# A change to a kernel

A Trainium2 kernel in Tile. Each change is traced through the code before it is run; then its result is given, and at the end why.

## The inputs

From the reference program:

~~~python
D_MODEL = 2048
BATCH = 1
SEQ = 512
DEPTH = 1
DEC_BATCH = 8
DEC_SEQ = 4
PAST_LEN = 4096
PAGE_SIZE = 128
D_MIX = D_MODEL
W_A = D_MIX // 2
W_B = D_MIX - W_A
HGRN_EXPAND = 128
H_A = W_A // HGRN_EXPAND
DK = HGRN_EXPAND
DV = W_A // H_A
CONV_W = 3
N_META = 16
CHUNK = 64
EPS = 1e-6
F_FLOOR = 1e-30
SPLITS = (W_A, W_A, W_A, W_A, W_B, W_B, W_B, W_B)
D_IN = sum(SPLITS)
kernel_name = "hymba_hgrn2_shortconv_decode_step"
_drawn_inputs = setup_inputs
def setup_inputs(seed: int = 0) -> dict:
    key = jax.random.key(seed)
    ks = jax.random.split(key, 12)
    f32 = jnp.float32
    return {
        "x_prompt": jax.random.normal(ks[0], (BATCH, SEQ, D_MODEL), f32),
        "x_sample": jax.random.normal(ks[1], (DEC_BATCH, DEC_SEQ, D_MODEL), f32),
        "state_hgrn": 0.5 * jax.random.normal(ks[2], (DEPTH, DEC_BATCH, H_A, DK, DV), f32),
        "state_conv": jax.random.normal(ks[3], (DEPTH, DEC_BATCH, CONV_W - 1, W_B), f32),
        "meta_tokens": jax.random.normal(ks[4], (N_META, D_MODEL), f32),
        "w_in": jax.random.normal(ks[5], (DEPTH, D_MODEL, D_IN), f32) * D_MODEL ** -0.5,
        "conv_w": jax.random.normal(ks[6], (DEPTH, CONV_W, W_B), f32) * CONV_W ** -0.5,
        "lb_param": 0.5 * jax.random.normal(ks[7], (DEPTH, H_A * DK), f32),
        "hgrn_norm_w": 1.0 + 0.02 * jax.random.normal(ks[8], (DEPTH, DV), f32),
        "w_out": jax.random.normal(ks[9], (DEPTH, D_MIX, D_MODEL), f32) * D_MIX ** -0.5,
        "pre_norm_w": 1.0 + 0.02 * jax.random.normal(ks[10], (DEPTH, D_MODEL), f32),
        "post_norm_w": 1.0 + 0.02 * jax.random.normal(ks[11], (DEPTH, D_MODEL), f32),
    }
def setup_inputs(seed=0):
    import zlib
    import numpy as np
    out = dict(_drawn_inputs(seed))
    spreads = {}
    factors = {}
    for name, (base, spread) in spreads.items():
        noise = np.random.default_rng([zlib.crc32(name.encode()), seed]).standard_normal(out[name].shape)
        drawn = base * np.exp(spread * noise) if base else spread * noise
        out[name] = __import__('jax').numpy.asarray(drawn.astype(out[name].dtype))
    for name, factor in factors.items():
        out[name] = (out[name] * factor).astype(out[name].dtype)
    return out
~~~

## The kernel

This version passes the check below. Parts that the changes do not touch are left out, as marked.

~~~python
from contextlib import ExitStack
import concourse.bass as bass
import concourse.tile as tile
from concourse import mybir
from concourse.masks import make_identity
from concourse._compat import with_exitstack
F32 = mybir.dt.float32
F32R = mybir.dt.float32r
F16 = mybir.dt.float16
BF16 = mybir.dt.bfloat16
I32 = mybir.dt.int32
U8 = mybir.dt.uint8
# ... lines 13 to 16 left out
P = 128
D = 2048
KT = D // P
SEQ = 512
NM = 16
NB = 8
TS = 4
NS = NB * TS
H = 8
LS = NM
L0 = NM + NS
TOK = NM + NS + SEQ
NOUT = NS + SEQ
W = SEQ // 2
MS = SEQ
EPS = 1e-6
FLOOR = 1e-30
KC = 8
TH = TOK // 2
LEVELS = (1, 2, 4, 8, 16, 32, 64)
KI = (0, 2, 1, 3)
# ... lines 38 to 43 stand in the diff
class _InOrder:
    def __init__(self, tc, eng):
        self.tc, self.eng = tc, eng
    def __getattr__(self, name):
        op = getattr(self.eng, name)
        return lambda *a, **k: self.tc.keep_in_program_order(op(*a, **k))
@with_exitstack
def hymba_kernel(
    ctx: ExitStack,
    tc: tile.TileContext,
    x_prompt, x_sample, state_hgrn, state_conv, meta_tokens, w_in, conv_w, lb_param,
    hgrn_norm_w, w_out, pre_norm_w, post_norm_w, masks, bmask,
    y_prompt, y_sample, ns_hgrn_p, ns_conv_p, ns_hgrn_s, ns_conv_s,
):
    nc = tc.nc
    V, A, G, T = (_InOrder(tc, e) for e in (nc.vector, nc.scalar, nc.gpsimd, nc.tensor))
    const = ctx.enter_context(tc.tile_pool(name="const", bufs=1))
    wpool = ctx.enter_context(tc.tile_pool(name="wpool", bufs=1))
    mixp = ctx.enter_context(tc.tile_pool(name="mixp", bufs=1))
    ps_mm = ctx.enter_context(tc.tile_pool(name="ps_mm", bufs=3, space=PSUM))
    mid = ExitStack()
    ps_lv = mid.enter_context(tc.tile_pool(name="ps_lv", bufs=2, space=PSUM))
    ps_o = mid.enter_context(tc.tile_pool(name="ps_o", bufs=1, space=PSUM))
# ... lines 67 to 73 stand in the diff
    flat = big[:, 0:KT * NOUT]
    spare = big[:, KT * NOUT:KT * TOK]
# ... lines 76 to 85 stand in the diff
    xs = xr.tile([48, D], F32, name="xs")
    xp = [xr.tile([P, D], F32, name=f"xp{i}") for i in range(4)]
    ident = const.tile([P, P], F32, name="ident")
    make_identity(nc, ident)
    turned = xr.tile([L0, 72], F32, name="turned")
    for a, hf in enumerate((1, 0, 1)):
# ... lines 92 to 94 left out
    epst = const.tile([P, 1], F32, name="epst")
    V.memset(epst, EPS)
    mask = const.tile([P, 8, W], U8, name="mask")
    bm = const.tile([3 * NS, NB], F32, name="bm")
    cst = const.tile([P, 8, 18], F32, name="cst")
# ... lines 100 to 104 left out
    units = [(g * 1024 + i * P) for i in range(H) for pr in PAIRS for g in pr[0:2]]
    NP = len(units) // 2
    raws = {}
    ws = {}
    sws = {}
    wts = {}
    def wide(t):
# ... lines 112 to 119 stand in the diff
        raws[p, key] = raw
    def load_pair(p):
        if p < NP:
            for key in ("11", "21", "22", "12"):
                load_w(p, key)
        elif p < NP + 4:
            load_to(2 * (p - NP) + 2)
    nld = npr = 0
    def load_to(n):
# ... lines 129 to 135 stand in the diff
                raws.setdefault(nld, []).append(raw)
            nld += 1
    def prep_to(n):
        nonlocal npr
        load_to(n)
# ... lines 141 to 148 stand in the diff
            raws.pop(npr)
            npr += 1
    nc.scalar.dma_start(xs[0:NM], meta_tokens)
    nc.scalar.dma_start(xs[NM:L0], x_sample.rearrange("b t d -> (b t) d"))
    nc.sync.dma_start(wpr, pre_norm_w[0].rearrange("(r c) -> r c", c=P))
    nc.sync.dma_start(xp[0], x_prompt[0, 0:P])
# ... lines 155 to 165 left out
    par = const.tile([P, P], F32, name="par")
    wpre = par[:, 0:16]
    lb = par[:, 32:40]
    oml = par[:, 40:48]
# ... lines 170 to 172 left out
    A.activation(par[:, 127:128], epst, AF.Sqrt)
    warm = ps_mm.tile([P, SEQ], F32, name="warm", tag="mm")
    def keep_busy(n, at=ident):
        for _ in range(n):
            T.matmul(warm[:, 0:P], at, ident, start=True, stop=True)
    pt = ps_o.tile([P, SEQ], F32, name="pt_pre", tag="o")
    def cw(j, c):
# ... lines 180 to 193 stand in the diff
        V.tensor_scalar(dst.bitcast(I32), src.bitcast(I32), 1, None, op0=ALU.logical_shift_right)
        V.tensor_scalar(dst.bitcast(I32), dst.bitcast(I32), -1.0, magic, op0=ALU.mult, op1=ALU.add)
        V.tensor_scalar(dst.bitcast(I32), dst.bitcast(I32), EXP, None, op0=ALU.bitwise_and)
    def scale_of_tokens():
        t = par[:, 116:117]
        T.transpose(pt[:, 0:16], wpr, ident[0:16, 0:16])
        V.tensor_copy(wpre, pt[:, 0:16])
        V.tensor_reduce(t, wpre, axis=AX.X, op=ALU.max, apply_absolute_value=True)
        V.tensor_tensor(t, t, t, op=ALU.mult)
        T.transpose(pt[0:1, 128:256], t, ident)
        m = par[0:1, 117:118]
        V.tensor_reduce(m, pt[0:1, 128:256], axis=AX.X, op=ALU.max)
        T.matmul(pt[:, 256:257], ones[0:1, :], m, start=True, stop=True)
        power(sxk[:, 0:1], pt[:, 256:257], float(0x5F3759DF + (8 << 23)))
# ... lines 208 to 274 stand in the diff
    def finish_side():
        while side["gen"] is not None:
            if next(side["gen"], 0) == 0:
                side["gen"] = None
    def tick():
        side["n"] += 1
        if side["gen"] is not None and side["n"] % side["every"] == 0:
            if next(side["gen"], 0) == 0:
                side["gen"] = None
    def mmk(o, w, x, k, off, first, last, onto=False):
        xh, xl = (t[:, k, off:TH] for t in x)
        T.matmul(o, w[:, 0, k, :], xh, start=first, stop=False, skip_group_check=onto)
        T.matmul(o, w[:, 0, k, :], xl, start=False, stop=False, skip_group_check=onto)
        T.matmul(o, w[:, 1, k, :], xh, start=False, stop=last, skip_group_check=onto)
    def mmtile(name, off):
        return ps_mm.tile([P, SEQ], F32, name=name, tag="mm")[:, 0:TH - off]
# ... lines 291 to 302 stand in the diff
            V.scalar_tensor_tensor(dst, o, c[:, 2:3], add, op0=ALU.mult, op1=ALU.subtract)
# ... lines 304 to 320 stand in the diff
                    sink(i, hf, o, None)
            for key in ("11", "12", "21", "22"):
                ws.pop((p, key))
            return
        aa = mmtile(f"ma{p}", off)
        cc = mmtile(f"mc{p}", off)
        dd = mmtile(f"md{p}", off)
        m1, q, t = (ev.tile([P, TH], F32, name=f"{t}_{p}", tag=t)[:, 0:n] for t in ("e1", "e2", "e3"))
        plan = (
            ("11", "b11", aa, True, lambda: put(p, 0, m1, aa)),
            ("s1", "t1", cc, True, lambda: put(p, 0, t, cc)),
            ("s2", "t2", aa, False, lambda: put(p, 0, q, aa)),
            ("12", "b21", dd, True, lambda: sink(0, 0, dd, m1)),
            ("s3", "t3", aa, False, lambda: sink(1, 1, aa, t)),
            ("s4", "b22", cc, False, lambda: sink(0, 1, cc, q)),
# ... lines 336 to 342 stand in the diff
    def norm_x(x, n, i):
        s0, z, r = rst[:n, 0, i:i + 1], rst[:n, 1, i:i + 1], rst[:n, 2, i:i + 1]
        A.activation(junk1[:n], x[:, 0:D // 2], AF.Square, accum_out=ssp[:n, i, 0:1])
        V.scalar_tensor_tensor(junk2[:n], x[:, D // 2:D], 1.0, x[:, D // 2:D], op0=ALU.mult,
                               op1=ALU.mult, accum_out=ssp[:n, i, 1:2])
        V.tensor_tensor(s0, ssp[:n, i, 0:1], ssp[:n, i, 1:2], op=ALU.add)
        A.activation(r, s0, AF.Sqrt, bias=epst[0:n], scale=1.0 / D)
        V.tensor_scalar(z, s0, -0.5 / D, -0.5 * EPS, op0=ALU.mult, op1=ALU.add)
        V.reciprocal(r, r)
        V.scalar_tensor_tensor(z, r, z, r, op0=ALU.mult, op1=ALU.mult)
        V.scalar_tensor_tensor(r, z, 1.5, r, op0=ALU.add, op1=ALU.mult)
        for c in range(2):
            c = slice(c * D // 2, (c + 1) * D // 2)
            (G if i > 2 else V).tensor_scalar(x[:, c], x[:, c], r, None, op0=ALU.mult)
    def turn_x(hf, k):
        pool, tag = ((ps_tr, "tr"), (ps_lv, "lv"))[k % 2]
        ps = pool.tile([P, SEQ], F32, name=f"xt{hf}_{k}", tag=tag)
        ks = slice(k * P, (k + 1) * P)
        T.transpose(ps[:, 0:48], xs[:, ks], turned[:, 24 * hf:24 * hf + 48])
        for b in range(2):
            T.transpose(ps[:, 48 + b * P:48 + (b + 1) * P], xp[2 * hf + b][:, ks], ident)
        A.activation(bf[:, hf, k, :], ps[:, 24:24 + TH], AF.Copy, scale=wsc[:, k:k + 1])
        if k % 2:
            n = f"b{1 + k // KC}{1 + hf}"
            kk = slice((k - 1) % KC, (k - 1) % KC + 2)
            h, l = xop(n)
            G.tensor_copy(h[:, kk], bf[:, hf, k - 1:k + 1])
            V.tensor_tensor(l[:, kk], bf[:, hf, k - 1:k + 1], h[:, kk], op=ALU.subtract)
    def t_steps():
        b11, b21, b12_, b22 = (bf[:, hf, KC * j:KC * j + KC] for hf in range(2) for j in range(2))
        def do(n, dst, a, b, op, eng, sign, c):
            c = slice(4 * c, 4 * c + 4)
            d = dst[:, c].rearrange("p k t -> p (k t)")
            h, l = (t[:, c].rearrange("p k t -> p (k t)") for t in xop(n))
            eng.tensor_tensor(d, a[:, c].rearrange("p k t -> p (k t)"), b[:, c].rearrange("p k t -> p (k t)"), op=op)
            A.activation(h, d, AF.Copy, scale=sign)
            V.scalar_tensor_tensor(l, d, sign, h, op0=ALU.mult, op1=ALU.subtract)
        for args in (("t1", b11, b11, b12_, ALU.subtract, G, 1.0), ("t3", b12_, b22, b12_, ALU.subtract, G, 1.0),
                     ("t2", b22, b22, b11, ALU.add, V, -1.0), ("t4", b21, b22, b21, ALU.subtract, V, 1.0)):
            for c in range(2):
                yield lambda args=args, c=c: do(*args, c)
    scale_of_tokens()
    norm_x(xs, 48, 0)
    norm_x(xp[0], P, 1)
    squares(0, ("11",))
    norm_x(xp[1], P, 2)
    squares(0, ("12",))
    keep_busy(4, raws[0, "12"][:, 0, :])
# ... lines 391 to 397 stand in the diff
        xn = f"b{1 + k // KC}{1 + hf}"
        mmk(o, ws[0, f"{a}{1 + k // KC}"], xop(xn), k % KC, 0, k == 0, k == KT - 1)
    LAG = 4
    def second(j):
        if j < 2:
            squares(0, (("21",), ("22",))[j])
        elif j == 2:
# ... lines 405 to 414 stand in the diff
        11: lambda: second(3),
        14: lambda: second(4),
    }
    for k in range(KT + LAG):
        if k < KT:
# ... lines 420 to 429 left out
    maskf = wpool.tile([P, 8, P], F32, name="maskf", tag="raw", bufs=6)
    scr = wpool.tile([NB * 2, 1024], F32, name="scr", tag="raw", bufs=6)
    nc.sync.dma_start(maskf, masks)
    nc.sync.dma_start(scr, state_conv[0].rearrange("b j c -> (b j) c"))
    load_pair(2)
    steps1 = prep_steps(1)
# ... lines 436 to 442 stand in the diff
    V, A, G, T = nc.vector, nc.scalar, nc.gpsimd, nc.tensor
    lbm = const.tile([P, 8], F32, name="lbm")
    lbe = const.tile([P, 8], F32, name="lbe")
    V.tensor_tensor(lbm, lb, lb, op=ALU.max)
    V.tensor_tensor(lbm, lb, lbm, op=ALU.subtract)
    A.activation(lbe, lbm, AF.Sigmoid)
    A.activation(lbm, lbm, AF.Sigmoid, scale=-1.0)
    V.reciprocal(lbm, lbm)
    V.tensor_tensor(lbe, lbe, lbm, op=ALU.mult)
    V.reciprocal(lbm, lbe)
    V.tensor_tensor(lbe, lbe, lbm, op=ALU.mult)
    V.tensor_tensor(lb, lbe, lbe, op=ALU.subtract)
    V.tensor_scalar(oml, lb, -1.0, 1.0, op0=ALU.mult, op1=ALU.add)
    V.tensor_copy(mask[:, :, 0:P], maskf)
    V.tensor_copy(mask[:, :, P:W], maskf)
    cbuf = const.tile([P, 8, 16], F32, name="cbuf")
# ... lines 459 to 465 left out
    ev = xin.enter_context(tc.tile_pool(name="ev", bufs=1, side="right"))
    work = att.enter_context(tc.tile_pool(name="work", bufs=1))
# ... lines 468 to 475 left out
    A.activation(q_m, ident[:, 0:1].to_broadcast([P, 320]), AF.Copy, scale=0.0)
# ... lines 477 to 480 left out
    def tl(name, n, bufs=1, p=P, dt=F32, pool=None):
        return (pool or work).tile([p, n], dt, name=name, tag=name, bufs=bufs)
# ... lines 483 to 487 left out
    def spread(t, n, m):
        return t.rearrange("p two (n o) -> p n two o", o=1).to_broadcast([P, n, 2, m])
    def sequence(t, hf, off, ms, q_order=False):
        e, od = (W, 0) if q_order else (0, W)
        n = 3 if off == 0 else 2
        m = t[:, ms:ms + 16 * n].rearrange("p (g h r) -> p g h r", h=2, r=8)[:, :, hf, :]
        r = t[:, od + P * hf:od + P * hf + P]
        yield m, slice(0, 8 * n), 8
        yield t[:, e + P * hf:e + P * hf + P], slice(8 * n, 8 * n + P), None
        yield r[:, ::-1], slice(8 * n + P, 8 * n + 2 * P), None
    def put_sequence(p, i, t, hf, off, ms, o, add, q_order=False):
        for d, c, r in sequence(t, hf, off, ms, q_order):
# ... lines 500 to 502 left out
            put(p, i, d, cut(o), cut(add) if add is not None else None)
    def two(t):
        return t.rearrange("p (h t) -> p h t", h=2)
    def head(h, p0, first=None):
        f = tl("f", 640)
        vt = tl("vt", 624)
        def fi(i, hf, o, add):
            put_sequence(p0, i, (f, vt)[i], hf, 0, MS, o, add)
        if first:
            fi(0, 0, first[0], None)
            fi(1, 0, first[1], None)
            o = mmtile("mm0_3", 0)
            for k in range(KT):
                if k % 4 == 0:
                    next(steps1)()
                plain(o, "2", 1, k)
                if k == 2:
                    fi(0, 1, first[2], None)
            for key in ("11", "12", "21", "22"):
                ws.pop((0, key))
# ... lines 523 to 525 left out
        A.copy(
            vt[:, MS + L0:624].rearrange("p (r t) -> p r t", r=2),
            vt[:, MS + NM:MS + L0].rearrange("p (o t) -> p o t", o=1).to_broadcast([P, 2, NS]),
# ... lines 529 to 531 left out
        def qz(i, hf, o, add):
            nonlocal q
            if i == 0:
                if q is None:
# ... lines 536 to 538 left out
            else:
                put(p0 + 1, i, two(g)[:, hf], o, add)
                zs = ev.tile([P, TH - 8], F32, name="zs", tag="xt")
                A.activation(zs, two(g)[:, hf], AF.Sigmoid)
                V.tensor_tensor(two(g)[:, hf], two(g)[:, hf], zs, op=ALU.mult)
        pair(p0 + 1, 8, qz, t_steps() if first else ())
        kb = tl("kb", 640)
        fu, ku = f[:, 0:MS + L0], kb[:, 0:MS + L0]
        A.activation(ku, fu, AF.Sigmoid, scale=-1.0)
# ... lines 548 to 558 stand in the diff
        v = tl("v", SEQ)
        A.copy(v, vps)
        yield
        vps2 = ps_tr.tile([P, SEQ], F32, name="vps2", tag="tr")
        T.transpose(vps2[0:NM, 0:P], vt[:, MS:MS + NM], ident)
        T.transpose(vps2[0:3 * NS, P:2 * P], vt[:, MS + NM:624], ident)
        vm, vs = spare[0:NM, 0:P], spare[0:NS, P:2 * P]
        vh = tl("vh", P, p=3 * NS, dt=F32R)
        A.copy(vm, vps2[0:NM, 0:P])
        A.copy(vs, vps2[0:NS, P:2 * P])
        A.copy(vh, vps2[0:3 * NS, P:2 * P])
        V.tensor_tensor(vh[NS:2 * NS], vps2[NS:2 * NS, P:2 * P], vh[NS:2 * NS].bitcast(F32),
                        op=ALU.subtract)
        def sums(a, b, n, shaped, tag):
            pd = work.tile([P, n], F32, name="pd", tag=tag, bufs=2 if tag == "kc" else 1)
            hl = awide.tile([P, NB * P], F32R, name="vbd", tag="vbd")
            hi, lo = hl[:, 0:n], hl[:, n:2 * n]
            V.tensor_tensor(shaped(pd), a, b, op=ALU.mult)
            A.copy(hi, pd)
            V.tensor_tensor(lo, pd, hi.bitcast(F32), op=ALU.subtract)
            yield
            ps = ps_lv.tile([P, SEQ], F32, name="lv0", tag="lv")
            T.matmul(ps[:, 0:n], ones_r, hi, start=True, stop=False)
            T.matmul(ps[:, 0:n], ones_r, lo, start=False, stop=True)
            return ps
        def level_s(li, m):
            pss = ps_tr.tile([P, SEQ], F32, name="lvs", tag="tr")[0:NS, 0:NS]
            T.matmul(pss, kb[:, MS + NM:MS + L0], q[:, MS:MS + NS], start=True, stop=True)
# ... lines 587 to 594 left out
        ps = yield from sums(swap(kb)[:, ::-1, :], swap(q), SEQ, swap, "kt")
        V.copy_predicated(
            a_t[:, 0:SEQ].rearrange("p (r c) -> p r c", c=P),
            mask[:, 0, 0:P].rearrange("p (o c) -> p o c", o=1).to_broadcast([P, 4, P]),
            ps.rearrange("p (r c) -> p r c", c=P),
# ... lines 600 to 609 left out
        def split_states(r):
            hl = awide.tile([P, NB * P], F32R, name="vbd", tag="vbd")
            src = s0[:, 4 * r:4 * r + 4, :].rearrange("p b v -> p (b v)")
            A.copy(hl[:, 0:SEQ], src)
            V.tensor_tensor(hl[:, SEQ:2 * SEQ], src, hl[:, 0:SEQ].bitcast(F32), op=ALU.subtract)
            s0r.append(hl)
        def old_states(r):
            hl = s0r[r]
            ps = ps_tr.tile([P, SEQ], F32, name="pss", tag="tr")
            for i in range(2):
                c = (2 * r + i) * 2 * NS
                hi, lo = (hl[:, a + i * W:a + (i + 1) * W] for a in (0, SEQ))
                if i:
                    T.matmul(ps[0:NS, 0:W], q_m[:, c:c + NS], lo, start=False, stop=False)
                T.matmul(ps[0:2 * NS, 0:W], q_m[:, c:c + 2 * NS], hi, start=(i == 0), stop=(i == 1))
                if i == 0:
                    T.matmul(ps[0:NS, 0:W], q_m[:, c:c + NS], lo, start=False, stop=False)
            for i in range(2):
                o = ps[0:2 * NS, i * P:(i + 1) * P]
# ... lines 629 to 634 left out
        for li, m in enumerate(LEVELS):
            n = W // (2 * m)
            if m == 1:
                ps = yield from sums(pairs(kb, 1)[:, :, ::-1, :], pairs(q, 1), W, lambda t: halves(t, 1), "kc")
            else:
                kc = tl("kc", W, bufs=2)
                A.copy(halves(kc, m), pairs(kb, m))
                yield
                ps = ps_lv.tile([P, SEQ], F32, name="lv", tag="lv")
                for j in range(2):
                    T.matmul(ps[:, j * P:(j + 1) * P], kc[:, j * P:(j + 1) * P],
# ... lines 646 to 648 left out
            V.copy_predicated(pairs(a_t, m), halves(mask[:, li + 1, :], m), halves(ps[:, 0:W], m))
# ... lines 650 to 656 left out
            V.tensor_tensor(pairs(kb, m), pairs(kb, m), spread(pk, n, m), op=ALU.mult)
            V.tensor_tensor(pairs(q, m), pairs(q, m), spread(pq, n, m), op=ALU.mult)
            if m <= 8:
                e = MS + (L0 if m <= 2 else NM)
                kv = halves(kb[:, MS:e], m)[:, :, 0, :]
                pv = pm[:, MS // m:e // m].rearrange("p (n two) -> p n two", two=2)
                V.tensor_tensor(kv, kv, pv[:, :, 1:2].to_broadcast([P, (e - MS) // (2 * m), m]), op=ALU.mult)
            if m <= 2:
                qv = halves(q[:, MS:MS + NS], m)[:, :, 1, :]
                pv = pm[:, (MS + NM) // m:(MS + L0) // m].rearrange("p (n two) -> p n two", two=2)
                V.tensor_tensor(qv, qv, pv[:, :, 0:1].to_broadcast([P, NS // (2 * m), m]), op=ALU.mult)
# ... lines 668 to 670 left out
            if 2 * m == TS:
                V.tensor_copy(
                    kbs.rearrange("p (r t) -> p r t", r=3),
                    kb[:, MS + NM:MS + L0].rearrange("p (o t) -> p o t", o=1).to_broadcast([P, 3, NS]),
# ... lines 675 to 678 left out
                V.tensor_tensor(ql, qs, qh.bitcast(F32), op=ALU.subtract)
# ... lines 680 to 682 left out
        yield
        kps = ps_tr.tile([P, SEQ], F32, name="kps", tag="tr")
        for j in range(4):
            T.transpose(kps[:, j * P:(j + 1) * P], kb[:, j * P:(j + 1) * P], ident)
        kt = tl("kt", SEQ)
        A.copy(kt, kps)
        kps2 = ps_tr.tile([P, SEQ], F32, name="kps2", tag="tr")
        T.transpose(kps2[0:NM, 0:P], kb[:, MS:MS + NM], ident)
# ... lines 691 to 693 left out
        A.copy(ktm, kps2[0:NM, 0:P])
        A.copy(kh, kps2[0:3 * NS, P:2 * P])
        V.tensor_tensor(kh[2 * NS:3 * NS], kps2[2 * NS:3 * NS, P:2 * P],
                        kh[2 * NS:3 * NS].bitcast(F32), op=ALU.subtract)
        st = work.tile([P, 5, P], F32, name="st", tag="st", bufs=1)
        yield
        dm = ps_tr.tile([P, SEQ], F32, name="dm", tag="tr")
        T.matmul(dm[:, 0:P], ktm, vm, start=True, stop=True)
        V.tensor_copy(st[:, 0, :], dm[:, 0:P])
        ds = ps_tr.tile([P, SEQ], F32, name="ds", tag="tr")
        for j in range(4):
            c = slice(j * P, (j + 1) * P)
            T.matmul(ds[:, c], kt[:, c], v[:, c], start=True, stop=True)
        for j in range(4):
# ... lines 708 to 714 stand in the diff
            c = slice(j * P, (j + 1) * P)
            cq = slice(QI[j] * P, (QI[j] + 1) * P)
            T.matmul(po[:, c], a_t[:, cq], v[:, KI[j] * P:(KI[j] + 1) * P], start=True, stop=False)
            T.matmul(po[:, c], q[:, cq], st[:, j, :], start=False, stop=True)
        sq = work.tile([P, 640], F32, name="sq", tag="kt")
        A.activation(sq[:, 0:SEQ], po, AF.Square)
        yield
        pso = ps_tr.tile([P, SEQ], F32, name="pso", tag="tr")
        po_s = pso[0:NS, 0:P]
        T.matmul(po_s, as_t, vs, start=True, stop=False)
        T.matmul(po_s, fold, sel, start=False, stop=True)
        A.activation(sq[0:NS, SEQ:640], po_s, AF.Square)
        V.tensor_reduce(ssq[:, 0:4], sq[:, 0:SEQ].rearrange("p (j v) -> p j v", v=P),
                        axis=mybir.AxisListType.X, op=ALU.add)
        V.tensor_reduce(ssq[0:NS, 4:5], sq[0:NS, SEQ:640], axis=mybir.AxisListType.X, op=ALU.add)
# ... lines 730 to 732 left out
        V.tensor_scalar(u.bitcast(I32), z.bitcast(I32), 1, None, op0=ALU.logical_shift_right)
        V.tensor_scalar(r.bitcast(I32), u.bitcast(I32), -1.0, float(0x5F3759DF), op0=ALU.mult, op1=ALU.add)
        for _ in range(3):
# ... lines 736 to 738 left out
        V.tensor_tensor(
            sq[:, 0:SEQ].rearrange("p (j v) -> p j v", v=P), po.rearrange("p (j v) -> p j v", v=P),
            r[:, 0:4].rearrange("p (j o) -> p j o", o=1).to_broadcast([P, 4, P]), op=ALU.mult,
        )
        V.tensor_scalar(sq[0:NS, SEQ:640], po_s, r[0:NS, 4:5], None, op0=ALU.mult)
        V.tensor_tensor(s0, s0, p4.rearrange("p (b o) -> p b o", o=1).to_broadcast([P, NB, P]),
                        op=ALU.mult)
        vbd = awide.tile([P, NB * P], F32R, name="vbd", tag="vbd")[0:3 * NS]
        V.tensor_tensor(
            vbd.rearrange("p (b v) -> p b v", b=NB),
            vh.bitcast(F32).rearrange("p (o v) -> p o v", o=1).to_broadcast([3 * NS, NB, P]),
            bm.rearrange("p (b o) -> p b o", o=1).to_broadcast([3 * NS, NB, P]), op=ALU.mult,
        )
        for i in range(2):
            yield
            dss = ps_tr.tile([P, SEQ], F32, name="dss", tag="tr")
# ... lines 755 to 761 stand in the diff
        for j in range(4):
            T.transpose(mps[:, j * P:(j + 1) * P], sq[:, j * P:(j + 1) * P], ident)
        def quad(t):
            return t.rearrange("p (j two c) -> p j two c", two=2, c=P)
        for tw in range(2):
            src = quad(mps)[:, :, tw, ::-1] if tw else quad(mps)[:, :, tw, :]
            V.scalar_tensor_tensor(quad(mixf[:, h, NS:NOUT])[:, :, tw, :], src, hnw,
                                   two(g)[:, :, 16 + tw * P:16 + (tw + 1) * P], op0=ALU.mult, op1=ALU.mult)
        yield
        mps2 = ps_tr.tile([P, SEQ], F32, name="mps2", tag="tr")
        T.transpose(mps2[:, 0:NS], sq[0:NS, SEQ:640], ident[0:NS, 0:NS])
        def groups(t):
            return t.rearrange("p (g h r) -> p g h r", h=2, r=8)
        for hf in range(2):
            V.scalar_tensor_tensor(groups(mixf[:, h, 0:NS])[:, :, hf], groups(mps2[:, 0:NS])[:, :, hf], hnw,
                                   g[:, hf * (TH - 8):hf * (TH - 8) + 16].rearrange("p (g r) -> p g r", r=8),
                                   op0=ALU.mult, op1=ALU.mult)
    def conv(c, p0):
        cs = tl("cs", 2 * (TH - 6), pool=ev)
        xt = tl("xt", 2 * (TH - 6), pool=ev)
        u = tl("u", SEQ + 2, pool=ev)
        us = ev.tile([P, NB, 6], F32, name="us", tag="us", bufs=1)
# ... lines 784 to 799 left out
        y = tl("y", NOUT, pool=ev)
        ym = tl("ym", NS, pool=ev)
        yp = two(y)[:, :, 16:]
        ysm = ym.rearrange("p (b t) -> p b t", t=TS)
        for j in range(3):
# ... lines 805 to 811 stand in the diff
                V.scalar_tensor_tensor(ysm, ssrc, cw(j, c), ysm, op0=ALU.mult, op1=ALU.add)
        for hf in range(2):
            V.tensor_copy(two(y)[:, hf, 0:16].rearrange("p (g r) -> p g r", r=8),
                          ym.rearrange("p (g h r) -> p g h r", h=2, r=8)[:, :, hf, :])
        V.tensor_copy(cst[:, c, 0:2], u[:, SEQ:SEQ + 2])
        V.tensor_copy(cst[:, c, 2:18].rearrange("p (b j) -> p b j", j=2), us[:, :, 4:6])
        gz = ev.tile([P, NOUT], F32, name="gz", tag="cs")
        def bz(i, hf, o, add):
            yh, gh = two(y)[:, hf], two(gz)[:, hf]
            if i == 0 and add is None:
                V.scalar_tensor_tensor(yh, o, scs[p0 + 1][0][:, 1:2], yh, op0=ALU.mult, op1=ALU.mult)
            elif i == 0:
                t = ev.tile([P, TH - 8], F32, name="bg", tag="xt")
                put(p0 + 1, i, t, o, add)
                V.tensor_tensor(yh, yh, t, op=ALU.mult)
            else:
                put(p0 + 1, i, gh, o, add)
                zs = ev.tile([P, TH - 8], F32, name="zs", tag="xt")
                A.activation(zs, gh, AF.Sigmoid)
# ... lines 831 to 837 left out
    for i in range(H):
# ... lines 839 to 843 left out
    ps_x = ctx.enter_context(tc.tile_pool(name="ps_x", bufs=4, space=PSUM))
    ps_y = ctx.enter_context(tc.tile_pool(name="ps_y", bufs=1, space=PSUM))
    opa = ctx.enter_context(tc.tile_pool(name="opa", bufs=1))
    mh = [opa.tile([P, NOUT], F32R, name=f"mh{e}") for e in range(EARLY)]
    ml = [opa.tile([P, NOUT], F32R, name=f"ml{e}") for e in range(EARLY)]
    def split(e):
        A.copy(mh[e], mixf[:, e, :])
        V.tensor_tensor(ml[e], mixf[:, e, :], mh[e].bitcast(F32), op=ALU.subtract)
# ... lines 852 to 854 left out
    op = ctx.enter_context(tc.tile_pool(name="op", bufs=1, side="right"))
# ... lines 856 to 859 left out
    cso = op.tile([18, SEQ], F32, name="cso", tag="wpo", bufs=2)
    cso2 = op.tile([18, SEQ], F32, name="cso2", tag="wpo", bufs=2)
    def conv_state(i, t):
        pc = ps_y.tile([P, SEQ], F32, name="pc", tag="y")
        for c in range(4):
            T.transpose(pc[0:18, c * P:(c + 1) * P], cst[:, 4 * i + c, :], ident)
        A.copy(t, pc[0:18, :])
# ... lines 867 to 874 stand in the diff
            return flat[:, (i - 1) * D + c.start:(i - 1) * D + c.stop]
        j, d = divmod(c.start, D // 2)
        return yts[j][:, d:d + c.stop - c.start]
    ROWS_A = (1, 2, 0)
    SA = NS + W
    ND = D // W
# ... lines 881 to 884 left out
    def load_res(i):
        a, b = RT[i]
        t = op.tile([P, D], F32, name="xres", tag="xres", bufs=4)
# ... lines 888 to 893 left out
    def load_wpo(g):
        wpo = op.tile([P, SEQ], F32, name="wpo", tag="wpo", bufs=2)
        nc.gpsimd.dma_start(wpo, post_norm_w[:, g * SEQ:(g + 1) * SEQ].to_broadcast([P, SEQ]))
        wpos[g] = wpo
    def steps(dp, c, late):
        for k in range(4):
            wh, wl = wts[n0 + 2 * dp + c // 2][c % 2]
            yield 4 * c + k, wide(wh)[:, k, :], wide(wl)[:, k, :]
            if late and later and (k == 3 or dp == ND - 1 and (k > 0 or c > 0)):
                fn, *args = later.pop(0)
                fn(*args)
    def feat(o, dp, c, d):
        s_ = slice(d * P, (d + 1) * P)
        for e, wh, wl in steps(dp, c, d):
            T.matmul(o, wh[:, s_], mh[e][:, 0:SA], start=(e == 0), stop=False)
            T.matmul(o, wh[:, s_], ml[e][:, 0:SA], start=False, stop=False)
            T.matmul(o, wl[:, s_], mh[e][:, 0:SA], start=False, stop=(e == KT - 1))
    def toks(o, dp, c, t):
        s_ = slice(SA + t * P, SA + (t + 1) * P)
        for e, wh, wl in steps(dp, c, True):
            T.matmul(o, mh[e][:, s_], wh, start=(e == 0), stop=False)
            T.matmul(o, mh[e][:, s_], wl, start=False, stop=False)
            T.matmul(o, ml[e][:, s_], wh, start=False, stop=(e == KT - 1))
    def take_feat(o):
        yT = op.tile([P, SA], F32, name="yT", tag="yT", bufs=4)
        A.copy(yT, o)
        yTs.append(yT)
    def take(o, dp, i):
        n = RT[i][1] - RT[i][0]
        ys = yt_of(i, slice(dp * W, (dp + 1) * W))
        jk = op.tile([P, W], F32, name="jk", tag="jk", bufs=2)
        A.activation(jk[0:n], o, AF.Square, accum_out=acc[0:n, i, dp:dp + 1])
# ... lines 926 to 928 left out
    def turn_y(i, dp, ts, where=(ps_y, "y")):
# ... lines 930 to 932 left out
        for k, yT in enumerate(ts):
# ... lines 934 to 937 left out
    def turn(dp, *where):
        ts = list(yTs)
# ... lines 940 to 945 left out
    def load_res0():
        for c in (0, D // 2):
            t = wpool.tile([P, KC, P], F32, name="xres0", tag="raw", bufs=6).rearrange("p k e -> p (k e)")[0:NS]
            nc.gpsimd.dma_start(t, x_sample.rearrange("b t d -> (b t) d")[:, c:c + D // 2])
            xs0.append(t)
    def most():
        V.tensor_reduce(fin[:, 0, :], acc[:, :, 0:ND - 1], axis=mybir.AxisListType.X, op=ALU.add)
        V.tensor_scalar(fin[:, 0, :], fin[:, 0, :], 1.0 / D, EPS, op0=ALU.mult, op1=ALU.add)
        V.tensor_scalar(fin[:, 1, :], fin[:, 0, :], -0.5, None, op0=ALU.mult)
        A.activation(fin[:, 2, 0:1], epst, AF.Sqrt)
    CUTS = {
        1: ((0, 512, False), (512, 1024, False), (1024, D, False)),
        2: ((0, 512, True), (512, 1024, True), (1024, 1536, True), (1536, D, True)),
        0: ((0, 1024, False), (1024, D, False)),
        3: ((0, 704, False), (1408, D, True), (704, 1408, False)),
        4: ((0, 384, False), (1536, D, True), (384, 896, False), (896, 1536, False)),
    }
    ORD = (0, 2, 1), (0, 2, 1, 3)
    def scale_of(i):
        n = RT[i][1] - RT[i][0]
        last = acc[0:n, i, ND - 1:ND]
        part, zp, r, z = (fin[0:n, j, i:i + 1] for j in range(4))
        A.activation(r, last, AF.Sqrt, bias=part, scale=1.0 / D)
        V.tensor_scalar(z, last, -0.5 / D, zp, op0=ALU.mult, op1=ALU.add)
        V.reciprocal(r, r)
        V.scalar_tensor_tensor(z, r, z, r, op0=ALU.mult, op1=ALU.mult)
        V.scalar_tensor_tensor(r, z, 1.5, r, op0=ALU.add, op1=ALU.mult)
    def add(i, j):
# ... lines 974 to 977 left out
        if both:
            A.activation(yt, yt, AF.Copy, scale=r)
# ... lines 980 to 992 left out
    for dp in range(ND):
# ... lines 994 to 1001 left out
        if dp < ND - 1:
            for c in range(4):
                if c % 2 == 0:
                    prep_to(n0 + 2 * dp + c // 2 + 2)
# ... lines 1006 to 1015 left out
        else:
            prep_to(n0 + KT)
# ... lines 1018 to 1039 left out
_INS = ['x_prompt', 'x_sample', 'state_hgrn', 'state_conv', 'meta_tokens', 'w_in', 'conv_w',
# ... lines 1041 to 1043 left out
def _constants():
# ... lines 1045 to 1048 left out
    for i, w in enumerate(LEVELS):
        ok = (t[:, None] // (2 * w) == t[None, :] // (2 * w)) & (t[:, None] // w != t[None, :] // w)
        m[:, i + 1] = ok
    b = (np.arange(3 * NS)[:, None] % NS // TS == np.arange(NB)[None, :]).astype(np.float32)
    return m, b
def kernel(**inputs):
    import numpy as _np
    import concourse.bacc as _bacc
# ... lines 1057 to 1063 stand in the diff
    for name, a in given:
        arrays[f"in_{name}_dram"] = a
        args.append(nc.dram_tensor(f"in_{name}_dram", a.shape, _mybir.dt.from_np(a.dtype), kind="ExternalInput").ap())
    for i, (shape, dtype) in enumerate(_OUTS):
        dt = _mybir.dt.from_np(_np.dtype(dtype))
        args.append(nc.dram_tensor(f"out_{i}_dram", shape, dt, kind="ExternalOutput").ap())
# ... lines 1070 to 1073 left out
~~~

## The check

Each version is built for the chip and then run in the instruction-level simulator with its race detector on. The run must end, and the outputs must be finite and agree with the reference within bounds. A version can fail by a data race, a semaphore race, a deadlock, NaN or inf, wrong values, a read of memory that it has not written, or a refusal by the build. The simulator fills memory that was never written with NaN and refuses most reads of bytes that still belong to an earlier tile. Tile gives a tile its slot at its first write; tiles of one tag take their slots in the order in which the code first writes them, while other ready work may be reordered; a deadlock over slots is found when the kernel is built.

## Change 1, to the kernel above

~~~diff
--- before.py
+++ after.py
@@ -38,6 +38,7 @@
 QI = (2, 0, 3, 1)
 EARLY = 7
 PAIRS = ((1, 2, 0), (0, 3, 8), (5, 6, 6), (4, 7, 8))
+SEVEN = (0, 1, 2)
 PLAIN = 2
 MAGIC = float(0x5F3759DF + (14 << 23))
 EXP = 0x7F800000
@@ -67,7 +68,7 @@
     ps_tr = mid.enter_context(tc.tile_pool(name="ps_tr", bufs=2, space=PSUM))
     xin = ExitStack()
     xpool = xin.enter_context(tc.tile_pool(name="xpool", bufs=1, side="right"))
-    XN = ("b11", "b21", "b22", "t1", "t2", "t3", "t4")
+    XN = ("b11", "b21", "b12", "b22", "t1", "t2", "t3", "t4")
     xo = {n: xpool.tile([P, 2, KC, TH], F16, name=f"x_{n}") for n in XN}
     big = mixp.tile([P, KT * TOK], F32, name="big")
     bf = big.rearrange("p (h k t) -> p h k t", h=2, k=KT)
@@ -76,10 +77,7 @@
     mixf = flat.rearrange("p (e t) -> p e t", e=KT)
     att = ExitStack()
     awide = att.enter_context(tc.tile_pool(name="awide", bufs=1))
-    b12 = [awide.tile([P, KC, TH], F16, name=f"b12_{i}", tag=t) for i, t in enumerate(("s0", "vbd"))]
     def xop(n):
-        if n == "b12":
-            return b12
         return [xo[n][:, i] for i in range(2)]
     pre = ExitStack()
     xr = pre.enter_context(tc.tile_pool(name="xr", bufs=1))
@@ -112,8 +110,7 @@
         return t.rearrange("p (k two) e -> p k (two e)", two=2)
     def load_w(p, key):
         i, j = int(key[0]) - 1, int(key[1]) - 1
-        own = key == "22"
-        raw = wpool.tile([P, KC, P], F32, name=f"raw{key}_{p}", tag="raw22" if own else "raw", bufs=3 if own else 6)
+        raw = wpool.tile([P, KC, P], F32, name=f"raw{key}_{p}", tag="raw", bufs=6)
         c0 = units[2 * p + i]
         src = w2d[j * KC * P:(j + 1) * KC * P, c0:c0 + P]
         nc.sync.dma_start(raw, src.rearrange("(k p) e -> p k e", p=P))
@@ -129,7 +126,7 @@
         nonlocal nld
         while nld < min(n, KT):
             for kc in range(KT // KC):
-                raw = wpool.tile([P, KC, P], F32, name=f"rawo_{nld}_{kc}", tag="raw22", bufs=3)
+                raw = wpool.tile([P, KC, P], F32, name=f"rawo_{nld}_{kc}", tag="raw", bufs=6)
                 dp, c = divmod(nld * 2 + kc, 4)
                 src = w_out[0][c * SEQ:(c + 1) * SEQ, dp * W:(dp + 1) * W]
                 nc.sync.dma_start(wide(raw), src.rearrange("(k p) e -> p k e", p=P))
@@ -141,8 +138,8 @@
         while npr < min(n, KT):
             for kc in range(KT // KC):
                 raw = raws[npr][kc]
-                wh = wpool.tile([P, KC, P], F32R, name=f"wh_{npr}_{kc}", tag="w", bufs=6)
-                wl = wpool.tile([P, KC, P], F32R, name=f"wl_{npr}_{kc}", tag="raw", bufs=6)
+                wh = wpool.tile([P, KC, P], F32R, name=f"wh_{npr}_{kc}", tag="w", bufs=8)
+                wl = wpool.tile([P, KC, P], F32R, name=f"wl_{npr}_{kc}", tag="w", bufs=8)
                 A.copy(wh, raw)
                 V.tensor_tensor(wl, raw, wh.bitcast(F32), op=ALU.subtract)
                 wts.setdefault(npr, []).append((wh, wl))
@@ -180,14 +177,12 @@
         return par[:, 64 + j * 8 + c:64 + j * 8 + c + 1]
     ssp = xr.tile([P, 5, 2], F32, name="ssp")
     rst = xr.tile([P, 3, 5], F32, name="rst")
-    onesb = const.tile([P, P], BF16, name="onesb")
     ones = xr.tile([P, P], F32, name="ones")
     ones_r = const.tile([P, P], F32R, name="ones_r")
     V.memset(ones, 1.0)
     V.tensor_copy(ones_r, ones)
-    V.tensor_copy(onesb, ones)
     V.memset(ssp, 1.0)
-    junk = wpool.tile([P, KC * P], BF16, name="junk")
+    junk = wpool.tile([P, KC * P], U8, name="junk")
     junk1 = xo["t3"].rearrange("p h k t -> p (h k t)")[:, 0:KC * P].bitcast(BF16)
     junk2 = xo["t4"].rearrange("p h k t -> p (h k t)")[:, 0:KC * P].bitcast(BF16)
     def power(dst, src, magic):
@@ -208,67 +203,64 @@
         V.tensor_scalar(wsc, wpre, sxk[:, 0:1], None, op0=ALU.mult)
         V.tensor_scalar(sxk[:, 1:2], sxk[:, 0:1].bitcast(I32), -1.0, float(381 << 23), op0=ALU.mult, op1=ALU.add)
     def squares(p, keys):
-        t = sws.setdefault(p, wpool.tile([P, 8], F32, name=f"sq_{p}", tag="sq", bufs=4))
+        t = sws[p] if p in sws else sws.setdefault(p, wpool.tile([P, 8], F32, name=f"sq_{p}", tag="sq", bufs=3))
         for key in keys:
             c = ("11", "12", "21", "22").index(key)
             A.activation(junk, raws[p, key].rearrange("p k e -> p (k e)"), AF.Square, accum_out=t[:, c:c + 1])
     def scale_of_weights(p, cols=(0, 4), tag="tr"):
         t = sws[p]
-        sb = wpool.tile([P, 1], BF16, name=f"sb_{p}_{cols[0]}", tag="sb", bufs=3)
-        sc = wpool.tile([P, 3], F32, name=f"sc_{p}_{cols[0]}", tag="sc", bufs=4)
+        sb = wpool.tile([P, 2], F32R, name=f"sb_{p}_{cols[0]}", tag="sb", bufs=1)
+        sc = wpool.tile([P, 3], F32, name=f"sc_{p}_{cols[0]}", tag="sc", bufs=3)
         V.tensor_reduce(sc[:, 0:1], t[:, cols[0]:cols[1]], axis=AX.X, op=ALU.add)
-        V.tensor_copy(sb, sc[:, 0:1])
+        V.tensor_copy(sb, sc[:, 0:1].to_broadcast([P, 2]))
         pool = {"tr": ps_tr, "lv": ps_lv}[tag]
         ps = pool.tile([P, SEQ], F32, name=f"pss_{p}_{cols[0]}", tag=tag)
-        T.matmul(ps[:, 0:1], onesb, sb, start=True, stop=True)
+        T.matmul(ps[:, 0:2], ones_r, sb, start=True, stop=True)
         power(sc[:, 0:1], ps[:, 0:1], MAGIC)
         V.tensor_scalar(sc[:, 1:2].bitcast(I32), sc[:, 0:1].bitcast(I32), -1.0, sxk[:, 1:2], op0=ALU.mult, op1=ALU.add)
         V.tensor_scalar(sc[:, 2:3], sc[:, 1:2], -1.0, None, op0=ALU.mult)
         return sc
     scs = {}
-    def new_w(p, key):
-        if (p, key) not in ws:
-            own = key == "22"
-            ws[p, key] = wpool.tile([P, 2, KC, P], F16, name=f"w{key}_{p}", tag="w22" if own else "w", bufs=2 if own else 6)
-        return ws[p, key]
-    pin = tc.keep_in_program_order
-    def split_w(p, key, raw):
-        w = new_w(p, key)
+    def seven(p):
+        return p >= PLAIN and p % 4 in SEVEN
+    def split_w(p, key):
+        raw = raws[p, key]
+        w = ws[p, key] = wpool.tile([P, 2, KC, P], F16, name=f"w{key}_{p}", tag="w", bufs=8)
         s = scs[p][int(key[0] == "2")][:, 0:1]
-        keep = pin if key[0] == "s" else (lambda ins: ins)
-        keep(A.activation(w[:, 0], raw, AF.Copy, scale=s))
-        keep(V.scalar_tensor_tensor(w[:, 1].rearrange("p k e -> p (k e)"), raw.rearrange("p k e -> p (k e)"), s,
-                               w[:, 0].rearrange("p k e -> p (k e)"), op0=ALU.mult, op1=ALU.subtract))
-    def sum_w(p, key, into, add):
-        t = raws[p, into]
-        nc.gpsimd.dma_start(t, raws[p, add], accum_op=ALU.add)
-        raws[p, key] = t
+        A.activation(w[:, 0], raw, AF.Copy, scale=s)
+        V.scalar_tensor_tensor(w[:, 1].rearrange("p k e -> p (k e)"), raw.rearrange("p k e -> p (k e)"), s,
+                               w[:, 0].rearrange("p k e -> p (k e)"), op0=ALU.mult, op1=ALU.subtract)
+    def sum_w(p, key, a, b, into=None):
+        if into is None:
+            raws[p, key] = wpool.tile([P, KC, P], F32, name=f"{key}_{p}", tag="ssum", bufs=1)
+        else:
+            raws[p, key] = raws[p, into]
+        V.tensor_tensor(raws[p, key], raws[p, a], raws[p, b], op=ALU.add)
     def prep_steps(p):
-        yield lambda: squares(p, ("11", "21"))
+        if seven(p):
+            yield lambda: squares(p, ("22", "12"))
+            def first():
+                scs[p] = [scale_of_weights(p)] * 2
+                split_w(p, "11")
+            def s1():
+                sum_w(p, "s1", "21", "22")
+                split_w(p, "s1")
+            def s2():
+                sum_w(p, "s2", "s1", "11", "s1")
+                split_w(p, "s2")
+            def s3():
+                sum_w(p, "s3", "21", "11", "21")
+                split_w(p, "s3")
+            def last():
+                sum_w(p, "s4", "s2", "12", "s2")
+                split_w(p, "s4")
+                split_w(p, "22")
+            yield from (first, s1, s2, s3, lambda: split_w(p, "12"), last)
+            return
         yield lambda: squares(p, ("22", "12"))
         yield lambda: scs.__setitem__(p, [scale_of_weights(p)] * 2)
-        for key in ("11", "21", "22", "12"):
-            yield lambda key=key: split_w(p, key, raws[p, key])
-    AHEAD = (
-        (0, 0, lambda p: (split_w(p, "s2", raws[p, "s2"]), sum_w(p, "s4", "22", "12"))),
-        (0, 4, lambda p: split_w(p, "s4", raws[p, "s4"])),
-        (1, 0, lambda p: (split_w(p, "22", raws[p, "22"]), sum_w(p, "s1", "22", "21"))),
-        (1, 1, lambda p: (split_w(p, "11", raws[p, "11"]), sum_w(p, "s3", "21", "11"))),
-        (1, 3, lambda p: (split_w(p, "s1", raws[p, "s1"]), sum_w(p, "s2", "22", "11"))),
-        (1, 5, lambda p: split_w(p, "12", raws[p, "12"])),
-        (1, 6, lambda p: split_w(p, "s3", raws[p, "s3"])),
-        (2, 5, lambda p: squares(p, ("11", "21"))),
-        (2, 6, lambda p: (squares(p, ("12", "22")), scs.__setitem__(p, [scale_of_weights(p)] * 2))),
-    )
-    def step(p, j):
-        for ahead, at, fn in AHEAD:
-            q = p + ahead
-            if p + 1 == PLAIN:
-                at += 1
-            if PLAIN <= q < NP and at == j:
-                fn(q)
-        if p + 1 == NP and j in (5, 6):
-            prep_to(j - 4)
+        for key in ("11", "12", "21", "22"):
+            yield lambda key=key: split_w(p, key)
     side = {"gen": None, "every": 0, "n": 0}
     def start(gen, every):
         side.update(gen=gen, every=every, n=0)
@@ -291,12 +283,12 @@
     def product(o, p, key, xn, off, first, last):
         w, x = ws[p, key], xop(xn)
         for k in range(KC):
-            mmk(o, w, x, k, off, first and k == 0, last and k == KC - 1, p >= PLAIN and not first)
+            mmk(o, w, x, k, off, first and k == 0, last and k == KC - 1, seven(p) and not first)
             tick()
     def put(p, i, dst, o, add=None):
         c = scs[p][i]
         if add is None:
-            A.activation(dst, o, AF.Copy, scale=c[:, 2:3] if i and p >= PLAIN else c[:, 1:2])
+            A.activation(dst, o, AF.Copy, scale=c[:, 2:3] if i and seven(p) else c[:, 1:2])
         elif i == 0:
             V.scalar_tensor_tensor(dst, o, c[:, 1:2], add, op0=ALU.mult, op1=ALU.add)
         else:
@@ -304,17 +296,22 @@
     def pair(p, off, sink, extra=()):
         n = TH - off
         load_pair(p + 2)
+        nxt = list(prep_steps(p + 1)) if p + 1 < NP else [lambda: None] * 5 + [lambda: prep_to(1), lambda: prep_to(2)]
+        due = iter(nxt)
         extra = iter(extra)
-        if p < PLAIN:
+        def step(j):
+            if p == 1 and j == 0:
+                squares(2, ("11", "21"))
+            if seven(p) or j:
+                next(due, lambda: None)()
+            if j == 5 and p + 2 < NP:
+                squares(p + 2, ("11", "21"))
+        if not seven(p):
             for j in range(8):
                 hf, i, kk = j // 4, j // 2 % 2, j % 2
                 if kk == 0:
                     o = mmtile(f"mm{p}_{hf}_{i}", off)
-                if j == 0:
-                    squares(p + 1, ("11", "21"))
-                    squares(p + 1, ("12", "22"))
-                    scs[p + 1] = [scale_of_weights(p + 1)] * 2
-                step(p, j)
+                step(j)
                 next(extra, lambda: None)()
                 product(o, p, f"{i + 1}{kk + 1}", f"b{kk + 1}{hf + 1}", off, kk == 0, kk == 1)
                 if kk:
@@ -336,7 +333,7 @@
             ("22", "t4", aa, False, lambda: sink(1, 0, aa, None)),
         )
         for j, (key, xn, o, st, then) in enumerate(plan):
-            step(p, j)
+            step(j)
             product(o, p, key, xn, off, st, True)
             then()
             ws.pop((p, key))
@@ -391,7 +388,7 @@
     sc0 = scale_of_weights(0, (0, 2))
     keep_busy(6)
     scs[0] = [sc0, None]
-    split_w(0, "11", raws[0, "11"])
+    split_w(0, "11")
     load_pair(1)
     f0 = [mmtile(f"mm0_{j}", 0) for j in range(3)]
     def plain(o, a, hf, k):
@@ -405,10 +402,10 @@
             scs[0][1] = scale_of_weights(0, (2, 4))
         else:
             key = ("21", "22")[j - 3]
-            split_w(0, key, raws[0, key])
+            split_w(0, key)
     side_work = {
         1: lambda: norm_x(xp[2], P, 3),
-        3: lambda: split_w(0, "12", raws[0, "12"]),
+        3: lambda: split_w(0, "12"),
         6: lambda: second(0),
         8: lambda: second(1),
         10: lambda: second(2),
@@ -436,7 +433,9 @@
     for k in range(KT + LAG):
         if k < KT:
             turn_x(1, k)
-        if k in (8, 12, 16):
+        if k == 8:
+            squares(1, ("11", "21"))
+        if k in (12, 16):
             next(steps1)()
         if k >= LAG:
             plain(f0[2], "1", 1, k - LAG)
@@ -548,11 +547,11 @@
         A.activation(fu, fu, AF.Sigmoid)
         V.tensor_scalar(fu, fu, oml[:, h:h + 1], lb[:, h:h + 1], op0=ALU.mult, op1=ALU.add)
         V.tensor_scalar(fu, fu, FLOOR, None, op0=ALU.max)
-        V.tensor_scalar(ku, ku, oml[:, h:h + 1], None, op0=ALU.mult)
-        start(attend(h, f, kb, q, vt, g), 6 if h == H - 1 else 10)
+        A.activation(ku, ku, AF.Copy, scale=oml[:, h:h + 1])
+        start(attend(h, f, kb, q, vt, g), 6 if h == H - 1 else 11)
     def attend(h, f, kb, q, vt, g):
         s0 = awide.tile([P, NB, P], F32, name="s0", tag="s0")
-        nc.sync.dma_start(s0, state_hgrn[0, :, h].rearrange("b k v -> k b v"))
+        nc.gpsimd.dma_start(s0, state_hgrn[0, :, h].rearrange("b k v -> k b v"))
         vps = ps_tr.tile([P, SEQ], F32, name="vps", tag="tr")
         for j in range(4):
             T.transpose(vps[:, j * P:(j + 1) * P], vt[:, j * P:(j + 1) * P], ident)
@@ -708,7 +707,7 @@
             i = KI[j]
             V.scalar_tensor_tensor(st[:, j + 1, :], st[:, j, :], p128[:, i:i + 1],
                                    ds[:, i * P:(i + 1) * P], op0=ALU.mult, op1=ALU.add)
-        pin(nc.sync.dma_start(ns_hgrn_p[0, 0, h], st[:, 4, :]))
+        nc.gpsimd.dma_start(ns_hgrn_p[0, 0, h], st[:, 4, :])
         yield
         po = ps_o.tile([P, SEQ], F32, name="po", tag="o")
         for j in range(4):
@@ -755,7 +754,7 @@
             T.matmul(dss, kh, vbd[:, i * SEQ:(i + 1) * SEQ], start=True, stop=True)
             V.tensor_tensor(s0[:, 4 * i:4 * i + 4, :], s0[:, 4 * i:4 * i + 4, :],
                             dss.rearrange("p (b v) -> p b v", v=P), op=ALU.add)
-        pin(nc.sync.dma_start(ns_hgrn_s[0, :, h].rearrange("b k v -> k b v"), s0))
+        nc.gpsimd.dma_start(ns_hgrn_s[0, :, h].rearrange("b k v -> k b v"), s0)
         yield
         yield
         mps = ps_tr.tile([P, SEQ], F32, name="mps", tag="tr")
@@ -805,7 +804,7 @@
             src = two(u[:, j:j + SEQ])
             ssrc = us[:, :, j:j + TS]
             if j == 0:
-                V.tensor_scalar(yp, src, cw(j, c), None, op0=ALU.mult)
+                A.activation(yp, src, AF.Copy, scale=cw(j, c))
                 V.tensor_scalar(ysm, ssrc, cw(j, c), None, op0=ALU.mult)
             else:
                 V.scalar_tensor_tensor(yp, src, cw(j, c), yp, op0=ALU.mult, op1=ALU.add)
@@ -867,8 +866,8 @@
         cc = slice(i * SEQ, (i + 1) * SEQ)
         nc.gpsimd.dma_start(ns_conv_p[0, 0, :, cc], t[0:2])
         nc.gpsimd.dma_start(ns_conv_s[0, :, :, cc].rearrange("b j c -> (b j) c"), t[2:18])
-    yts = [wpool.tile([P, KC, P], F32, name=f"yts{i}", tag="w22", bufs=2).rearrange("p k e -> p (k e)")[0:NS]
-           for i in range(2)]
+    yts = [wpool.tile([P, KC, P], F32, name="yts0", tag="ssum", bufs=1).rearrange("p k e -> p (k e)")[0:NS],
+           op.tile([NS, D // 2], F32, name="yts1")]
     RT = [(0, NS)] + [(NS + i * P, NS + (i + 1) * P) for i in range(4)]
     def yt_of(i, c):
         if i:
@@ -1057,7 +1056,7 @@
     import concourse.tile as _tile
     from concourse import mybir as _mybir
     from concourse.bass_utils import run_bass_kernel_spmd as _run
-    nc = _bacc.Bacc("TRN2", target_bir_lowering=False, num_devices=1, dynamic_dma_scratch_size=1024)
+    nc = _bacc.Bacc("TRN2", target_bir_lowering=False, num_devices=1, dynamic_dma_scratch_size=2048)
     arrays, args = {}, []
     given = [(n, _np.ascontiguousarray(inputs[n])) for n in _INS]
     given += list(zip(("masks", "bmask"), _constants()))
~~~

### Trace

1. Hunks in order.
 - `SEVEN` is added. `XN` gains "b12" in xpool; the two awide tiles on tags s0/vbd go.
 - Tag `raw22` goes. All four weight loads and `rawo` use `raw`, bufs=6.
 - `wl` moves to `w`, which `wh` already used; bufs is now 8.
 - `onesb` goes and `junk` becomes U8.
 - `sq` has 3 bufs. `sb` is [P,2] F32R with 1 buf, `sc` has 3, and the matmul has two columns.
 - `split_w`, `sum_w` (VectorE instead of accumulating DMA, tag `ssum`) and `prep_steps` are rewritten.
 - `product`, `put` and `pair` test `seven(p)`. The startup calls follow.
 - `ku` and `yp` go to ScalarE, and the tick interval is 11 instead of 10.
 - The s0 load and both state stores go to gpsimd; `yts` is placed anew; DMA scratch is 2048.

2. Space. TOK=560 and TH=280, so b12 adds 2\*8\*280\*2 = 8960 bytes. The s0/vbd slots fall from 4480 to 4096 each: -768. raw22: -12288. w22: -8192. w: +8192. ssum: +4096. onesb: -256. junk: -1024. scratch: +1024. The sum is -256 before the small tags, which also shrink. In the output phase op gains 4096 for `yts1`, b12 is not counted if xin is closed by then, and wpool is down 9216. No growth in these two phases.

3. Which pairs use seven products? NP = 8\*4\*2/2 = 32. p=2 is seven, 3 plain, 4, 5, 6 seven, 7 plain, 31 plain. A seven pair calls `step` for j=0..6, seven `next(due)`. A plain pair skips j=0 and calls it for j=1..7, also seven. Seven preparation has squares, first, s1, s2, s3, 12, last: seven. Plain preparation has six. All are consumed.

4. Are all four `sq` columns written before the reduce? For p=1, `squares(1, ("11", "21"))` runs at k=8, 22/12 at k=12, the scale at k=16. Head's k=0,4,8,12 take the four splits. For p=2, 11/21 come in `if p == 1 and j == 0`, 22/12 at j=1, the scale at j=2. For p=3 columns 11/21 come at j=5 of pair 1, and the same line serves each later pair. Closed by `if j == 5 and p + 2 < NP`.

5. Sums. s1 = 21+22 in ssum; s2 = s1+11 in place; s3 = 21+11 over raw 21; s4 = s2+12 in place. The old code formed 22+21, +11, 21+11, +12: the same values. Does `s1` get overwritten before its split? `split_w(p, "s1")` is written first, and Tile orders the WAR. Raw 21 is overwritten after s1 has read it and after its squares. Raw 22 is now unchanged at its split. The in-place add is element for element at the same addresses, and `tensor_tensor` has no two-port mode.

6. `w` slots (4096 bytes for either dtype).
 - Seven after seven: at step j, j products are done and 7-j remain. At j=6 that is 1 + 7 = 8.
 - Plain before seven: at j=4, 4 + 3; at j=5 key 11 is finished, 3+4; at j=6, 2+5; at j=7, 1+7 = 8.
 - Head: 4+4 = 8.
 - Pair 31: `prep_to(1)` at j=6 gives 2+4. `prep_to(2)` at j=7 gives 1+8 = 9, above 8. Is this a deadlock? The last `wl` waits for the final product on key 22, which reads weights and inputs already made. Engines are no longer pinned (`V, A, G, T = nc.vector...`), so the scheduler can place that product first. No cycle is visible.
 - In the output loop two groups of four tiles fill 8; the last dp uses four c, also 8.

7. `raw` slots. At pair p, four raws of p+1 are live and two are free: p+2's 11 and 21, written first by `for key in ("11", "21", "22", "12")`, take them. Those are exactly what j=5 squares. Where p+1 is a seven pair, 22 and 12 wait for p+1's 11 and 21, done at s3. Does a load waiting in the sync queue block the work that frees it? The s0 load, the candidate, moved to gpsimd, and the state stores too. At startup pair 1's 22/12 and maskf/scr wait on pair 0's four splits, which need nothing later on sync. Closed on printed lines. `load_res0` takes two slots; the place of its call is left out.

8. ssum, bufs=1: pair p's s4 split precedes pair p+1's s1. `yts0` follows them all. `op` is created before `yts1`.

9. Scale. `T.matmul(ps[:, 0:2], ones_r, sb...)` has F32R on both sides, both written by VectorE; `ones_r` is filled before the first use. Only column 0 is read. Rounding could move the power of two, but sc[:,1] is derived from sc[:,0], so the descaling stays exact. sc: sc_0_0, sc_0_2, sc_1_0 fill 3; sc_2 comes in pair 1, after pair 0's sinks. Afterwards two are live. For sq it is one.

10. `junk` in U8: the squares are finite and the tile is only a discard. The Trainium skill ("ScalarE activation tables") says the accumulator adds the fp32 results, so the cast does not enter the sum. `accum_out` stays F32. Legal in SBUF, where the 4-byte write rule of PSUM does not apply.

11. Signs. The seven plan's aa tail needs -1 for i=1: `c[:, 2:3] if i and seven(p)`. Plain pair 3 uses +1. In `bz`, i=0 without an addend uses `scs[p0 + 1][0][:, 1:2]`, positive. Plain sinks arrive (0,0),(1,0),(0,1),(1,1), while the old plan had (1,1) before (0,1). Could the final write in `bz` depend on that order? Lines 831 to 837 are left out; not decided, though the `add is None` branch is there for plain use.

12. Attend pacing. Old: four pairs of 56 = 224 ticks, 22 advances. New: 56+64+56+56 = 232, 21 advances. Could a one-buffer tile be rewritten by the next head while attend still reads it? f's first write falls after 120+32 = 152 ticks, 13 advances (formerly 14). Visible yields put the end of the levels near 10. The new q comes at 208, 18 advances; po is read by 13. g's first write, at 216, comes at 19, with 18 visible yields: tight. g's buffers, further yields and the `finish_side` calls are left out, so this stays a risk and not a finding.

13. gpsimd DMAs. s0 is 128\*8 = 1024 runs of 512 bytes, 64 data descriptors per engine plus completion. If the ring takes 16 bytes each, 2048 bytes give 128 entries and 1024 would give 64; the growth covers it. The store of s0 and the next load share tag s0, so Tile makes the load wait for the release. Dropping `pin` removes only program order; the data waits remain.

14. `ku` and `yp`: Copy with a [P,1] scale already works in `turn_x`. Values match the multiply. b12 is written through `xop(n)` in `turn_x` before the plain products read it.

15. No fault follows from the printed lines. The riskiest new access is the shared `raw` tag under waiting sync loads, closed by `for key in ("11", "21", "22", "12")` with j=5 squaring only 11 and 21. What remains is slot deadlock through pacing or hidden lines, then a value fault in the hidden tail of `bz`. The forecast is a pass.

Verdict before the run: it passes the check (chance of passing: 77 in 100).

### Result

The version passed the check. It also gave the right result on a Trainium2 chip.

## Why change 1 passed

A near version deadlocked:

~~~text
DeadlockException: Deadlock detected!
Tile s0_1126 (needed by I-1127, InstDMACopy from kernel.py::559) is waiting for a slot of tag 's0' (without tag= or offset=, a tile's tag is its name) of pool 'awide' (bufs=1); all of that tag's slots are held by b12_0_90.
Tile vbd_1181 (needed by I-1183, InstTensorCopy from kernel.py::581) is waiting for a slot of tag 'vbd' (without tag= or offset=, a tile's tag is its name) of pool 'awide' (bufs=1); all of that tag's slots are held by b12_1_91.
[cut]
~~~

From that version to this one (the hunks that bear on the fault; 6 others are left out):

~~~diff
--- before.py
+++ after.py
@@ -69,5 +69,5 @@
     xin = ExitStack()
     xpool = xin.enter_context(tc.tile_pool(name="xpool", bufs=1, side="right"))
-    XN = ("b11", "b21", "b22", "t1", "t2", "t3", "t4")
+    XN = ("b11", "b21", "b12", "b22", "t1", "t2", "t3", "t4")
     xo = {n: xpool.tile([P, 2, KC, TH], F16, name=f"x_{n}") for n in XN}
     big = mixp.tile([P, KT * TOK], F32, name="big")
@@ -78,8 +78,5 @@
     att = ExitStack()
     awide = att.enter_context(tc.tile_pool(name="awide", bufs=1))
-    b12 = [awide.tile([P, KC, TH], F16, name=f"b12_{i}", tag=t) for i, t in enumerate(("s0", "vbd"))]
     def xop(n):
-        if n == "b12":
-            return b12
         return [xo[n][:, i] for i in range(2)]
     pre = ExitStack()
~~~

The easiest place to break is the lifetime of b12. In the kernel before the change its two halves sat in `awide` under tags `s0` and `vbd`, with bufs=1. That held because only pairs below `PLAIN` = 2 multiplied by "b12". `head` runs `pair(p0 + 1, ...)` before `start(attend(...))`, so pair 1's products were written before head 0 first wrote `s0` and `vbd`.

Now `if not seven(p)` also sends p = 3, 7, ..., 31 down the plain branch. There `f"b{kk + 1}{hf + 1}"` names b12 at j=4 and j=6. b12 must therefore live until pair 31, while each head's `attend` writes `s0` and `vbd`.

The near version kept the shared slots. Its message names the holders: `b12_0_90` holds 's0' against `s0_1126`, and `b12_1_91` holds 'vbd' against `vbd_1181`. The later plain pairs are likely what keep them held, since the message is cut before any reader.

The passing version puts "b12" in `XN`, so it has its own tile in `xpool`, and `xop` always returns `[xo[n][:, i] for i in range(2)]`. Tags `s0` and `vbd` then serve only attention tiles.

The deciding rule comes from the message and the check: a first write waits for a slot of its tag, and a cycle is found at build. The near version made no program; this one also ran right on the chip.

The trace in hindsight. The forecast was right, but the decisive risk was not named. Step 1 notes that the awide tiles go, step 2 only counts their bytes, and step 14 checks only that b12 is written before it is read. None asks how long b12 must live beside `s0` and `vbd`; step 15 ranks the `raw` tag highest.

Step 12 is false in "po is read by 13". On the printed yields advance 13 ends after the Square, and the `tensor_tensor` that reads `po` into `sq` comes in advance 14, still before 18.

The result settles the slot doubts of steps 6 and 7, the pacing doubt of step 12 and the hidden `bz` tail of step 11. Steps 11 and 12 rested on left-out lines; the 16-byte ring entry in step 13 was a guess.

To carry over. When a change sends later iterations back to an operand whose tile shares a bufs=1 tag with other tiles, find its new last reader and check that it is written before the next tile of that tag.
